# A change to a kernel

A Trainium2 kernel in Tile. Each change is traced through the code before it is run; then its result is given, and at the end why.

## The inputs

From the reference program:

~~~python
D_MODEL = 1024
BATCH = 1
SEQ = 512
DEPTH = 2
N_MIXERS = 2
N_ML_LAYERS = (DEPTH + 1) // 2
N_NSA_LAYERS = DEPTH // 2
RMS_EPS = 1e-6
LN_EPS = 1e-6
NEG_INF = -1e30
ML_INNER = 2 * D_MODEL
ML_HEADS = 4
ML_DH = ML_INNER // ML_HEADS
ML_CONV = 4
ML_QKV_BLK = 4
ML_NBLK = ML_INNER // ML_QKV_BLK
ML_CHUNK = 64
NSA_HEADS = 16
NSA_GROUPS = 4
NSA_HPG = NSA_HEADS // NSA_GROUPS
NSA_DK = 64
NSA_DV = 64
NSA_INNER = NSA_HEADS * NSA_DV
NSA_PROJ = NSA_HEADS * NSA_DK + 6 * NSA_GROUPS * NSA_DK + NSA_INNER + 3 * NSA_HEADS
ROPE_DIM = NSA_DK // 4
ROPE_THETA = 500000.0
CMP_BLOCK = 32
CMP_STRIDE = 16
CMP_HIDDEN = 2 * NSA_DK
SEL_BLOCK = 64
SEL_TOPK = 16
SEL_LOCAL = 2
SEL_FORCE = 1e9
SEL_Q_BLOCK = 16
WINDOW = 512
WIN_Q_BLOCK = 128
DEPTH_2 = 1
RWKV_HEAD_DIM = 64
RWKV_HEADS = D_MODEL // (2 * RWKV_HEAD_DIM)
RWKV_WIDTH = RWKV_HEADS * RWKV_HEAD_DIM
DECAY_LORA = 64
ICLR_LORA = 64
GATE_LORA = 128
GN_EPS = 64e-5
N_DIR = 2
DA_HEAD_DIM = 64
DA_V_DIM = 2 * DA_HEAD_DIM
def setup_inputs(seed=0):
    out = dict(first_inputs(seed))
    for name, value in second_inputs(seed + 1).items():
        if name != "x":
            out[name + "_2"] = value
    return out
def setup_inputs(seed=0):
    import zlib
    import numpy as np
    out = dict(_drawn_inputs(seed))
    spreads = {}
    factors = {'ml_ln_w': 4.722,
     'ml_skip': 7.352,
     'nsa_norm': 8.0,
     'nsa_b_gate': 8.0,
     'rwkv_w2_2': 8.0,
     'rwkv_a2_2': 6.936,
     'rwkv_k_k_2': 4.12,
     'rwkv_k_a_2': 2.784,
     'rwkv_ln_w_2': 4.015,
     'rwkv_ln_b_2': 34.817,
     'da_lk2_2': 5.39,
     'da_subln_w_2': 3.091,
     'norm_ple_2': 30.781}
    for name, (base, spread) in spreads.items():
        noise = np.random.default_rng([zlib.crc32(name.encode()), seed]).standard_normal(out[name].shape)
        drawn = base * np.exp(spread * noise) if base else spread * noise
        out[name] = __import__('jax').numpy.asarray(drawn.astype(out[name].dtype))
    for name, factor in factors.items():
        out[name] = (out[name] * factor).astype(out[name].dtype)
    return out
~~~

## The kernel

This version passes the check below. Parts that the changes do not touch are left out, as marked.

~~~python
import math
from contextlib import ExitStack
import numpy as np
import concourse.bass as bass
import concourse.tile as tile
from concourse import mybir
F32 = mybir.dt.float32
F32R = mybir.dt.float32r
AF = mybir.ActivationFunctionType
OP = mybir.AluOpType
AX = mybir.AxisListType
S = 512
# ... lines 13 to 54 left out
def prepare(I):
    A = {}
    I = {k: np.asarray(v) for k, v in I.items()}
# ... lines 58 to 103 left out
    t = np.arange(S)
    A["pT"] = I["p_2"][0, 0].T.reshape(2, 128, S)
    ang = t[:, None].astype(np.float32) * (np.float32(500000.0) ** (-np.arange(0, 16, 2, dtype=np.float32) / np.float32(16)))
    cs, sn = np.cos(ang).T, np.sin(ang).T
    rope = np.zeros((2, 128, S), np.float32)
# ... lines 109 to 129 left out
OUT_SHAPE = (8, 128, S)
# ... lines 131 to 141 left out
def _free(ap):
    n = 1
    for d in ap.shape[1:]:
        n *= d
    return n
class Issue:
# ... lines 148 to 154 stand in the diff
        n = _free(out)
        if op.startswith("dma"):
# ... lines 157 to 165 left out
        aps = sum(hasattr(x, "tensor") for x in list(a) + list(k.values()))
        if kind == "act":
            return 60 + 0.84 * n + (180 if k.get("accum_out") is not None else 0) + (90 if aps > 2 else 0)
        if kind == "pool":
            if op == "tensor_tensor":
                return 300 + 165 * n if OP.pow in a else 60 + 2.27 * n
            return 60 + {"tensor_scalar": 3.9, "tensor_copy": 3.45}.get(op, 0.5) * n
# ... lines 173 to 179 left out
    def at(self, name, kind):
        t, by = self.w.get(name, (0.0, kind))
        return t if by == kind else t + (300.0 if kind == "pe" else 130.0)
    def note(self, kind, op, a, k, r=None):
        aps = [x for x in a if hasattr(x, "tensor")]
        out = [k["out"] if "out" in k else aps.pop(0)]
        if k.get("accum_out") is not None:
            out.append(k["accum_out"])
# ... lines 188 to 191 left out
        for x in out:
            t = max(t, self.at(x.tensor.name, kind), self.r.get(x.tensor.name, 0.0))
        e = t + self.cost(kind, op, a, k, out[0])
        self.clk[kind] = e
        if LOG is not None:
            LOG.append((r, kind, op, t, e, self.label, [x.tensor.name for x in out], [x.tensor.name for x in aps]))
        if op.startswith("dma"):
            kind = "dma"
            e += 2000 + out[0].shape[0] * _free(out[0]) * 4 / 180.0
        for x in out:
            n = x.tensor.name
            self.w[n] = max(self.w.get(n, (0.0, 0))[0], e), kind
        for x in aps:
            n = x.tensor.name
            self.r[n] = max(self.r.get(n, 0.0), e)
    def spawn(self, gen, prio):
        self.n += 1
        self.parts.append([prio, self.n, gen, ()])
# ... lines 210 to 221 left out
    def run(self, done=None):
        while self.parts and not (done and done()):
            now = self.clk["pe"]
            best = None
            for p in self.parts:
# ... lines 227 to 229 left out
                key = (0, p[0], p[1]) if t <= now + SLACK else (1, t, p[0])
                if best is None or key < best[0]:
                    best = key, p
            assert best, "every part waits"
            p = best[1]
            self.label = p[2].__qualname__ if LOG is not None else ""
            try:
                y = next(p[2])
# ... lines 238 to 250 stand in the diff
        used = len(self.specs)
        self.specs.append(spec)
        self.split(used + ahead)
        self.load(used + ahead + 2)
        return self.q.pop(0)
    def split(self, upto):
        K, nc = self.K, self.K.nc
        while self.cast < min(self.n, upto):
            self.load(self.cast + 1)
            raw = self.raw.pop(0)
            hi = K.whi.tile([128, 1024], F32R, name="whi", tag="whi")
            lo = K.wlo.tile([128, 1024], F32R, name="wlo", tag="wlo")
            if len(self.hist) >= 3:
                nc.w[hi.tensor.name] = nc.w[lo.tensor.name] = nc.r.get(self.hist[-3], 0.0), "pe"
            self.hist.append(hi.tensor.name)
# ... lines 266 to 268 left out
            self.q.append((hi, lo))
    def load(self, upto):
        K, nc = self.K, self.K.nc
        while self.loaded < min(self.n, upto):
            t = K.wraw.tile([128, 1024], F32, name="wraw", tag="wraw")
            nc.sync.dma_start(t, self.dram[self.loaded])
            self.raw.append(t)
            self.loaded += 1
class Kern:
    def __init__(self, tc, ctx, A):
        self.tc, self.nc, self.A, self.ctx = tc, Issue(tc.nc), A, ctx
        P = lambda **k: ctx.enter_context(tc.tile_pool(**k))
        self.cp = P(name="cp", bufs=1)
        self.wraw = P(name="wraw", bufs=2)
        self.wlo = P(name="wlo", bufs=3)
# ... lines 284 to 291 stand in the diff
        self.cst = self.cp.tile([128, A["cst"].shape[1]], F32, name="cst")
        self.pc = self.cp.tile([128, NPC], F32, name="pc")
# ... lines 294 to 301 left out
        self.ones_r = self.cp.tile([128, 128], F32R, name="ones_r")
        nc.vector.tensor_copy(self.ones_r, self.ones)
# ... lines 304 to 311 stand in the diff
        self.next_norm = lambda m: None
# ... lines 313 to 319 left out
    def t2(self, name, dt=F32):
        return self.tmp.tile([128, S + 8], dt, name=name, tag="T2")[:, 0:S]
    def t2s(self, name, n, dt=F32):
# ... lines 323 to 347 stand in the diff
    def splits(self, name, srcs):
# ... lines 349 to 364 left out
        self.st = {"gain": gain, "h": [], "l": []}
    def norm_tile(self, k, x):
        nc, st = self.nc, self.st
# ... lines 368 to 370 left out
        st["h"].append(hi)
        st["l"].append(lo)
        self.norm_square(k, x)
    def norm_square(self, k, x, eng=None):
        nc, st = self.nc, self.st
# ... lines 376 to 382 left out
    def col_sums(self, p, src, rhs=None):
        rhs = self.ones[:, 0:1] if rhs is None else rhs
        n = rhs.shape[1]
# ... lines 386 to 396 left out
    def rstd(self, eps=1e-6):
        nc, st = self.nc, self.st
# ... lines 399 to 406 left out
        rb = self.t2("rb")
# ... lines 408 to 427 stand in the diff
    nc, A = K.nc, K.A
    K.norm_begin("ml_norm")
    st = K.st
    x0 = K.t2s("x0", 8)
    for k in range(8):
        nc.sync.dma_start(x0[k], A["xT"][k])
        if k == 0:
            K.ws.load(1)
    K.late_consts()
    g = K.t2s("xg", 8)
    for k in range(8):
        nc.vector.tensor_scalar(g[k], x0[k], K.col("ml_norm", k), None, op0=OP.mult)
        st["h"].append(K.t2("x%dh" % k, F32R))
        st["l"].append(K.t2("x%dl" % k, F32R))
        nc.scalar.copy(st["h"][k], g[k])
        if k == 1:
            K.ws.split(1)
# ... lines 445 to 448 left out
    K.spawn(K.rstd(), 0)
# ... lines 450 to 475 left out
    K.spawn(gate_weights(), 1)
    xc, vt, sz, wv, am = {}, {}, {}, {}, {}
    G = K.psa()
    ng = [0]
    def gmm(w, x):
        nc.tensor.matmul(G, w, x, start=(ng[0] == 0), stop=(ng[0] == 63))
# ... lines 482 to 488 stand in the diff
        xcm = xi[:, 8:]
        if c == 0:
            wv[0] = K.t2("wv").rearrange("p (a c) -> p a c", c=128)
            nc.sync.dma_start(wv[0], A["wv"][:, 4 * h:4 * h + 4])
        w = wv[0]
        yield xcm
        hi, lo = K.split2("xi", xcm)
        t = [K.t2("cv%d" % i) for i in range(4)]
        for i in range(4):
            nc.scalar.activation(t[i], xi[:, 5 + i:5 + i + S], AF.Copy, scale=K.col("conv_w", 16 * i + m))
        nc.gpsimd.tensor_tensor(t[0], t[0], t[1], OP.add)
        nc.gpsimd.tensor_tensor(t[2], t[2], t[3], OP.add)
        yield w, lo, wg[0], wg[1]
        pv = K.psb((128, 4, 128))
        for i in range(4):
            nc.tensor.matmul(pv[:, i], xcm[:, 128 * i:128 * i + 128], w[:, c], start=True, stop=True)
        v = vt[m] = K.t2("vt").rearrange("p (i c) -> p i c", c=128)
        nc.scalar.copy(v, pv)
        gx, gc = (w[:, 16 * m:16 * m + 128] for w in (wg[1], wg[0]))
        gmm(gx, hi)
        gmm(gx, lo)
        yield t[2]
        nc.vector.tensor_tensor(t[0], t[0], t[2], OP.add)
        yield t[0]
        y = K.t2("xc")
        nc.scalar.activation(y, t[0], AF.Silu, bias=K.col("conv_b", m))
        yield y
        yh, yl = K.split2("xc", y)
        xc[m] = y
        yield yl
        gmm(gc, yh)
        gmm(gc, yl)
        if c == 3:
            centred(h)
        if ng[0] == 64:
# ... lines 524 to 532 stand in the diff
        w = K.t2s("wqk", 2)
        for n in range(2):
# ... lines 535 to 541 left out
    zdone = [0]
    hdone = [0]
# ... lines 544 to 558 stand in the diff
        nc.scalar.copy(g[0:16], G[0:16])
        K.give(G)
# ... lines 561 to 574 left out
        nc.vector.tensor_tensor_scan(F, K.ones[0:4, 0:1].to_broadcast([4, S]), mn, 0.0, OP.mult, OP.add)
# ... lines 576 to 587 left out
        d = K.dr.tile([8, S], F32, name="grow")
# ... lines 589 to 596 left out
    def decay(h):
        nmb, e2b = K.t2("nmb"), K.t2("e2b")
        nc.sync.dma_start(nmb, gr["d"][h:h + 1].to_broadcast([128, S]))
        nc.sync.dma_start(e2b, gr["d"][4 + h:5 + h].to_broadcast([128, S]))
# ... lines 601 to 609 left out
    def scores(h):
# ... lines 611 to 618 left out
        def keys(c):
# ... lines 620 to 666 left out
    def values(h, sh, sl, e2b):
# ... lines 668 to 756 left out
    K.cos, K.sin = K.t2s("rope", 2)
# ... lines 758 to 785 left out
def begin_nsa(K):
    nc, A = K.nc, K.A
    K.norm_begin("nsa_norm")
    K.xd = K.dr.tile([8, 128, S], F32, name="xd1")
# ... lines 790 to 801 left out
    K.next_norm = final
def stage_nsa(K):
    nc, A, N = K.nc, K.A, K.nsa
    v = nc.vector
    st = K.st
    K.spawn(K.rstd(), 0)
    tri, cany, cpe, cw2 = N["tri"], N["cany"], N["cpe"], N["cw2"]
    cm = N["cmask"].rearrange("p (i c) -> p i c", c=32)
    done = {"pairs": 0, "proj": 0, "branches": 0}
    kc = K.t2("kcmp")[:, 0:128].rearrange("p (g c) -> p g c", c=32)
    vb = K.t2("vblk").rearrange("p (g c) -> p g c", c=128)
    nc.gpsimd.memset(vb, 0.0)
    KH, KL, vv, qq, zz, cmp = {}, {}, {}, {}, {}, set()
    gt = K.small("gate", (128, 4, 16, 3), 1)
    def scaled(ps, name):
        t = K.t2(name)
        v.tensor_tensor(t, ps, st["rb"], OP.mult)
        return t
    project = K.project
    W = "nsa_w_in"
    def conveyor():
        xe = {}
        for n, o in enumerate((1024, 1280)):
            xe[n] = [K.t2("xe").rearrange("p (g t) -> p g t", g=2) for m in range(2)]
            for m in range(2):
                def compressed(ps, n=n, m=m):
# ... lines 828 to 833 left out
                            else:
                                v.tensor_copy(o, i)
# ... lines 836 to 842 stand in the diff
                def keys(ps, b=b, m=m):
                    t = scaled(ps, "k")
                    kr = yield from rope(K, t)
# ... lines 846 to 852 stand in the diff
        for k in range(8):
            if k % 2 == 0:
                wh, wl = K.ws.next([(W, 128 * (k + d), o) for d in range(2) for o in (1792, 1920, 2304, 2432)])
# ... lines 856 to 862 left out
        for i in range(4):
            vv[i] = K.t2("vv")
            nc.scalar.activation(vv[i], pv[i], AF.Copy, scale=st["rt"][:, i:i + 1])
            K.give(pv[i])
        def gates(ps):
            t = K.t2("gl")
            v.tensor_tensor(t[0:48], ps[0:48], st["rb"][0:48], OP.mult)
            a = PCOLS["b_gate"][0]
            nc.scalar.activation(t[0:48], t[0:48], AF.Tanh, bias=N["hb"], scale=0.5)
# ... lines 872 to 879 left out
        hb = K.small("hbg", (128, 1), 1)
# ... lines 881 to 887 stand in the diff
            def query(ps, pr=pr):
# ... lines 889 to 895 stand in the diff
                v.scalar_tensor_tensor(zh, ps, 0.5, st["rb"], op0=OP.mult, op1=OP.mult)
                nc.scalar.activation(th, zh, AF.Tanh)
                nc.gpsimd.tensor_tensor(th, th, zh, OP.mult)
# ... lines 899 to 905 stand in the diff
        w1 = K.t2s("cw1", 4)
# ... lines 907 to 924 left out
        h1, th = K.t2("h1")[:, 0:128], K.t2("h1t")[:, 0:128]
        nc.scalar.activation(th, ph, AF.Tanh, scale=0.5)
        nc.scalar.activation(h1, ph, AF.Copy, scale=0.5)
        v.scalar_tensor_tensor(h1, th, 1.0, h1, op0=OP.add, op1=OP.mult)
# ... lines 929 to 933 left out
        else:
# ... lines 935 to 941 left out
            for e in range(2):
                nc.scalar.copy(vb[32 * e:32 * e + 32, :, 64 * e:64 * e + 64], p[32 * e:32 * e + 32])
# ... lines 944 to 946 left out
    def pair(pr):
        g = pr // 2
        q = qq.pop(pr)
# ... lines 950 to 958 left out
        qr = yield from rope(K, q)
# ... lines 960 to 969 left out
        v.tensor_tensor(rc, rc, gt[:, :, 2 * pr:2 * pr + 2, 0], OP.mult)
        v.tensor_tensor(pc, pc, rc[:, :, :, None].to_broadcast([128, 4, 2, 32]), OP.mult)
        O = {}
        fin = []
        for b in range(2):
            K.spawn(branch(pr, b, qs, O, fin), 10 + pr)
        yield pc, K.free_banks(1)
# ... lines 977 to 979 left out
        pct = K.t2("pct")
# ... lines 981 to 987 stand in the diff
        K.give(O[0])
        yield y
        ys[pr] = K.split2("y", y)
        done["pairs"] += 1
    def branch(pr, b, qs, O, fin):
        g = pr // 2
        yield lambda: done["branches"] < BAHEAD
        done["branches"] += 1
        mb, sw, rc = (K.small(n, (128, 4, 2), 4) for n in ("mb", "sw", "rc"))
        P = {}
        for e in range(2):
            s3, s2, s1 = K.t2s("P", 3)
            P[3, e], P[2, e], P[1, e], P[0, e] = s3, s2[:, 0:384], s1[:, 0:256], s1[:, 256:384]
        yield qs
        def exps(i):
            for e in range(2):
                nc.scalar.activation(P[i, e], P[i, e], AF.Exp, bias=mb[:, i, e:e + 1], scale=-1.0,
                                     accum_out=sw[:, i, e:e + 1])
        for i in (3, 2, 1, 0):
            w = 128 * i + 128
            for e in range(2):
# ... lines 1009 to 1012 left out
                v.tensor_tensor_reduce(out=P[i, e], in0=sc, in1=tri[:, 512 - w:], op0=OP.add, op1=OP.min,
                                       scale=-0.125, scalar=3e38, accum_out=mb[:, i, e:e + 1])
            yield K.room(2)
# ... lines 1016 to 1018 left out
        v.tensor_tensor(rc, rc, gt[:, :, 2 * pr:2 * pr + 2, 1 + b], OP.mult)
        for i, e in ((3, 0), (3, 1), (1, 0), (2, 0), (2, 1), (1, 1), (0, 1), (0, 0)):
            if (i, e) in ((3, 0), (2, 0)):
                nc.scalar.activation(P[i, e], P[i, e], AF.Copy, scale=rc[:, i, e:e + 1])
            elif (i, e) in ((3, 1), (2, 1), (0, 1)):
                v.tensor_scalar(P[i, e], P[i, e], rc[:, i, e:e + 1], None, op0=OP.mult)
            else:
                nc.gpsimd.tensor_scalar(P[i, e], P[i, e], rc[:, i, e:e + 1], None, op0=OP.mult)
        yield P[3, 1], P[0, 0], P[2, 0], K.room(2), lambda: 0 in O
        pts = None
        def pv(j, pts):
# ... lines 1030 to 1036 stand in the diff
                pt = K.psb()[:, 0:L[j]]
                for i in range(j, 4):
                    nc.tensor.transpose(pt[:, 128 * (i - j):128 * (i - j) + 128],
                                        P[i, e][:, 128 * j:128 * j + 128], K.ident)
                s = K.t2("PT")[:, 0:L[j]]
                nc.scalar.copy(s, pt)
                new.append(s)
# ... lines 1044 to 1047 left out
            yield K.room(2)
        yield pts
        pv(3, pts)
        done["branches"] -= 1
        fin.append(b)
    xd = K.xd
    def out():
# ... lines 1055 to 1061 stand in the diff
            for k in range(8):
                if k == 7 and 7 not in ys:
                    yield lambda: 7 in ys
                if k == 7:
                    yield ys[7][1]
# ... lines 1067 to 1072 stand in the diff
        done["out"] = 1
    K.spawn(conveyor(), 30)
    K.spawn(out(), 31)
    nc.run(lambda: "out" in done)
# ... lines 1077 to 1081 left out
def begin_mix(K):
# ... lines 1083 to 1085 left out
    st = K.st
    st["acc"] = [None, None]
    K.xd = K.dr.tile([8, 128, S], F32, name="xd2")
    M = K.mix = {}
    M["smask"] = K.tmp.tile([128, S + 8], F32, name="smask", tag="T2")
    nc.sync.dma_start(M["smask"], A["smask"])
    M["reset"] = K.tmp.tile([128, S + 8], F32, name="reset", tag="T2")
# ... lines 1093 to 1108 left out
    def final(k):
# ... lines 1110 to 1113 left out
        st["h"].append(hi)
        st["l"].append(lo)
# ... lines 1116 to 1123 left out
    K.next_norm = final
def rstd_double(K):
    nc, st = K.nc, K.st
# ... lines 1127 to 1142 left out
    rb = K.t2("rb")
    nc.scalar.copy(rb, K.spread_out(t))
    st["rt1"], st["rt"], st["rb"] = rt[:, 0], rt[:, 1], rb
def stage_mix(K):
    nc, A, MX, st = K.nc, K.A, K.mix, K.st
    v, g, act = nc.vector, nc.gpsimd, nc.scalar
    mm, tr = nc.tensor.matmul, nc.tensor.transpose
    K.spawn(rstd_double(K), 0)
    W = "w_in_2"
    sm = MX["smask"]
    mask = lambda i: sm[:, 64 * i:64 * i + 64]
# ... lines 1154 to 1160 stand in the diff
    def bc(m, n):
        return m[:, None, :].to_broadcast([m.shape[0], n, m.shape[1]])
    def lambdas():
# ... lines 1164 to 1172 left out
        ev["lam"] = True
    def shifted(i, name, done):
        def then(ps):
            up = K.tmp.tile([128, S + 8], F32, name="up", tag="T2")
            v.memset(up[:, 3:4], 0.0)
            v.memset(up[:, 516:517], 0.0)
            v.tensor_tensor(up[:, 4:516], ps, st["rb"], OP.mult)
            yield up
            t = K.t2s("us", 3)
            act.activation(t[0], up[:, 4:516], AF.Copy, scale=c0[:, i:i + 1])
            act.activation(t[1], up[:, 3:515], AF.Copy, scale=K.col("mu_p", i))
            act.activation(t[2], up[:, 5:517], AF.Copy, scale=K.col("mu_n", i))
            g.tensor_tensor(t[0], t[0], t[1], OP.add)
            yield t[0]
            u = K.t2(name)
# ... lines 1188 to 1194 stand in the diff
                act.activation(u, u, AF.Tanh)
            elif name == "g":
                act.activation(u, u, AF.Tanh, scale=0.5)
                v.tensor_scalar(u, u, 0.5, 0.5, op0=OP.mult, op1=OP.add)
            lin[name] = u
        return done
    lora = {}
    def lora_mm(name, d, ct):
        r = slice(0, 128) if d is None else HALF[d]
        ps = K.psb()
# ... lines 1205 to 1212 stand in the diff
        act.activation(ta, lora_mm("a", d, ct), AF.Tanh, bias=hb[:, 8 + 4 * d + ct:8 + 4 * d + ct + 1], scale=0.5)
        yield tw
# ... lines 1215 to 1221 left out
        v.tensor_scalar(kd, ta, ka[:, ct:ct + 1], ka[:, 4 + ct:5 + ct], op0=OP.mult, op1=OP.add)
        g.tensor_tensor(kd, kd, k, OP.mult)
        kds.append(kd)
        v.tensor_scalar(ta, ta, -0.5, -0.5, op0=OP.mult, op1=OP.add)
        yield cs
        P, IP = K.t2("P"), K.t2("IP")
        act.activation(IP, cs, AF.Exp, scale=CDEC)
        act.activation(P, cs, AF.Exp, scale=-CDEC)
# ... lines 1230 to 1244 left out
        ps = K.psb((128, 8, 64))
# ... lines 1246 to 1256 left out
        order = list(range(7)) if d == 0 else list(range(7, 0, -1))
# ... lines 1258 to 1267 left out
        K.spawn(products(d, c64(P), c64(IP), r, kd, Z, LX, AL, E1B, E2), 3)
# ... lines 1269 to 1272 left out
        def mmc(lhs, rhs):
            ps = K.psb((128, 8, 64))
            for c in range(8):
# ... lines 1276 to 1281 stand in the diff
            Dn = c64(Dn)
            yield Dn
            X = c64(K.t2("X"))
            v.tensor_tensor(X, mmc(Nt, Dn), bc(mask(LEV + n), 8), OP.mult)
            yield X
# ... lines 1287 to 1292 stand in the diff
        for hf in range(2):
            ps = K.psb((128, 4, 128))
# ... lines 1295 to 1301 left out
            B.append(K.t2("B").rearrange("p (c l) -> p c l", l=128))
            act.copy(B[hf], ps)
        for hf in range(2):
            yield lambda: len(E1B) == 2
            yield B[hf], E1B[hf]
            for e in range(2):
                h = HALF[e]
                ps = K.psb((128, 4, 128))
# ... lines 1310 to 1315 stand in the diff
        for n, c in enumerate(order):
            nx = c + (1 if d == 0 else -1)
# ... lines 1318 to 1332 left out
        K.give(SQ)
        K.give(Y)
        ev["units"] -= 1
        ev["done"] += 1
        fin.append(d)
    def products(d, P, IP, r, kd, Z, LX, AL, E1B, E2):
        pl = P[:, :, 63:64] if d == 0 else P[:, :, 0:1]
        for e in range(2):
            h = HALF[e]
            for hf in range(2):
# ... lines 1343 to 1345 left out
                v.tensor_tensor(Z[e, hf][h, :, 64 - 64 * e:128 - 64 * e], P[h, q], c64(r)[h, q], OP.mult)
        yield LX[0], LX[1], K.room(2)
# ... lines 1348 to 1374 left out
    def pair(ct):
# ... lines 1376 to 1392 left out
        ps = K.psb((128, 8, 64))
# ... lines 1394 to 1417 left out
        ps = K.psb()
        mm(ps, K.bones, bo, start=True, stop=True)
# ... lines 1420 to 1437 left out
        ps = K.psb((128, 8, 64))
# ... lines 1439 to 1442 left out
        y = K.t2("ya")
        act.activation(c64(y), ps, AF.Identity, bias=K.col("rln_b", ct), scale=K.col("rln_w", ct))
        g.tensor_tensor(y, y, bo, OP.add)
        yield y
        v.tensor_tensor(y, lora_mm("g", None, ct), y, OP.mult)
        ya[ct] = y
        if ct < 3:
            nc.sync.dma_start(yd[4 + ct], y)
    vh, vl, qk = {}, {}, {}
    def da_values():
        yield K.free_banks(4)
        pv = [K.psa() for i in range(4)]
        for k in range(8):
            if k % 2 == 0:
                wh, wl = K.ws.next([(W, 128 * (k + j), 128 * m) for j in range(2) for m in range(23, 27)])
# ... lines 1458 to 1465 left out
        for i in range(4):
            for h in range(4):
                act.activation(t[h][:, i], pv[i][:, 128 * h:128 * h + 128], AF.Copy, scale=st["rt"][:, i:i + 1])
            K.give(pv[i])
        for h in range(4):
            vh[h], vl[h] = K.split2("dv", t[h].rearrange("p i c -> p (i c)"))
    def da_in(h):
        for n, o in ((0, 15), (1, 19)):
            def then(ps, n=n):
                q = K.t2("q")
                v.scalar_tensor_tensor(q, ps, 1.0 if n else 0.125, st["rb"], op0=OP.mult, op1=OP.mult)
                yield q
# ... lines 1478 to 1484 stand in the diff
        yield lambda: (h, 0) in qk and (h, 1) in qk and 3 in vl and "lam" in ev and ev["da"] < 2
        ev["da"] += 1
        qs, ks = qk.pop((h, 0)), qk.pop((h, 1))
        mx, sw, rc = (K.small(n, (128, 4, 2)) for n in ("dmx", "dsw", "drc"))
        yield qs + list(ks[0]) + list(ks[1])
        P = {}
        for i in range(4):
            yield K.room(2)
            for e in range(2):
# ... lines 1494 to 1498 left out
                P[i, e] = K.t2("P")
                act.activation(P[i, e], sc, AF.Exp, bias=mx[:, i, e:e + 1], accum_out=sw[:, i, e:e + 1])
            if i % 2:
# ... lines 1502 to 1506 left out
                for j in (i - 1, i):
                    v.scalar_tensor_tensor(P[j, 0], P[j, 1], sw[:, j, 1:2], P[j, 0], op0=OP.mult, op1=OP.add)
        ev["scored"] += 1
        yield P[3, 0], K.free_banks(1)
        O = K.psa()
        hv = [slice(128 * j, 128 * j + 128) for j in range(4)]
        pts = None
        for j in range(4):
            yield K.room(1)
            b = slice(128 * j, 128 * j + 128)
            pt = K.psb()
            for i in range(4):
                tr(pt[:, 128 * i:128 * i + 128], P[i, 0][:, b], K.ident)
            new = K.split2("PT", pt)
            if pts:
                yield pts
                K.mm3(O, vh[h][:, hv[j - 1]], vl[h][:, hv[j - 1]], *pts, j == 1, False)
            pts = new
        yield pts
        K.mm3(O, vh[h][:, hv[3]], vl[h][:, hv[3]], *pts, False, True)
        sq = K.t2("sq")
        act.activation(sq, O, AF.Square)
# ... lines 1529 to 1543 left out
        v.scalar_tensor_tensor(t, O, lam[:, 5:6], rs, op0=OP.mult, op1=OP.mult)
        K.give(O)
        nc.sync.dma_start(yd[h], t)
        yb[h] = True
        ev["da"] -= 1
    def da_rest():
        for h in range(1, 4):
            yield lambda: ev["scored"] == h
            yield from da_in(h)
    def gate(n, m):
        def then(ps):
            t = K.t2("gz")
            v.tensor_tensor(t, ps, st["rb"], OP.mult)
            yield t
# ... lines 1558 to 1567 stand in the diff
            yield lambda: len(ya) >= ct - CAHEAD
# ... lines 1569 to 1575 stand in the diff
                yield from da_values()
                yield from da_in(0)
# ... lines 1578 to 1588 stand in the diff
    def branch_out(w, y, then):
        gt = {}
        for m in range(2):
            gt[m] = K.t2("gt")
            nc.sync.dma_start(gt[m], gd[(8 if w[:2] == "da" else 0) + m])
        for m in range(8):
            if m % 2 == 0:
                wh, wl = K.ws.next(wtile(w, 128 * m, 0, 4) + wtile(w, 128 * m + 128, 0, 4))
            if m < 6:
                gt[m + 2] = K.t2("gt")
                nc.sync.dma_start(gt[m + 2], gd[(8 if w[:2] == "da" else 0) + m + 2])
# ... lines 1600 to 1605 left out
            then(m, gt.pop(m))
    def back(n):
        t = K.t2s("yin", 4)
        for k in range(4):
            if n and k == 3:
                t[k] = ya[k]
# ... lines 1612 to 1614 left out
    def merge_b():
        yield lambda: len(yb) == 4 and ev["gates"] == 16
        t = back(0)
        yield t
        y = K.splits("yb", t)
        yield y[3][1]
        yield from branch_out("da_w_o_2", y, lambda m, t: mg.append(t))
        K.spawn(merge_a(), 40)
    def merge_a():
        yield lambda: len(ya) == 4
        t, rs1 = back(1), K.spread(st["rt1"])
        y = K.splits("ya", t[:3])
        yield ya[3]
        y.append(K.split2("ya", ya[3]))
        yield y[3][1]
        mh = {}
        def then(m, t):
            g.tensor_tensor(t, t, mg[m], OP.add)
            if m:
                mh[m - 1] = K.split2("m", mg[m - 1])
            mg[m] = t
        yield from branch_out("rwkv_w_o_2", y, then)
        mh[7] = K.split2("m", mg[7])
        rb1 = K.t2("rb")
        act.copy(rb1, K.spread_out(rs1))
        K.begin_next()
        for m in range(8):
# ... lines 1642 to 1645 left out
            wh, wl = K.ws.next(wtile("w_out_2", 128 * m))
# ... lines 1647 to 1653 left out
        ev["out"] = True
    K.xd_mix = K.xd
    load_rope(K)
    K.spawn(lambdas(), 2)
# ... lines 1658 to 1663 stand in the diff
def begin_ffn(K):
    K.norm_begin("norm_ffn")
    K.next_norm = lambda k: K.norm_tile(k, K.x[k])
def stage_ffn(K):
    nc, st = K.nc, K.st
    v = nc.vector
    K.spawn(K.rstd(), 0)
    done = []
    def conveyor():
        for f in range(2):
            a = {}
            for m in range(16):
                def hidden(ps, a=a, m=m):
                    t = K.t2("ff")
                    v.scalar_tensor_tensor(t, ps, 0.0, st["rb"], op0=OP.max, op1=OP.mult)
                    yield t
# ... lines 1680 to 1691 stand in the diff
                    if k not in a:
                        yield lambda: k in a
                    if m == 0:
                        yield a[k][1]
# ... lines 1696 to 1701 stand in the diff
        done.append(True)
    K.spawn(conveyor(), 5)
    nc.run(lambda: done)
# ... lines 1705 to 1709 left out
    K.ple = K.splits("p", p)
    K.next_norm = lambda k: K.norm_tile(k, K.x[k])
def stage_ple(K):
    nc, st = K.nc, K.st
    v = nc.vector
    K.spawn(K.rstd(), 0)
    pp, done = [], []
    def conveyor():
        for m in range(8):
            if m % 4 == 0:
                wh, wl = K.ws.next([("w_ple_proj_2", 128 * k, 128 * (m + i)) for i in range(4) for k in range(2)])
# ... lines 1721 to 1724 left out
            pp.append(K.t2("pp"))
# ... lines 1726 to 1728 left out
        for m in range(8):
            def gated(ps, m=m):
                t = K.t2("pg")
                v.tensor_tensor(t, ps, st["rb"], OP.mult)
                yield t
                nc.scalar.activation(t, t, AF.Tanh, scale=0.5)
                yield t
                v.scalar_tensor_tensor(t, t, 1.0, pp[m], op0=OP.add, op1=OP.mult)
# ... lines 1737 to 1743 stand in the diff
def begin_out(K):
    nc = K.nc
    K.st = {}
    K.scaled = K.t2s("out", 8)
    def final(k):
        K.norm_square(k, K.x[k])
        nc.scalar.activation(K.scaled[k], K.x[k], AF.Copy, scale=K.col("norm_fin", k))
    K.next_norm = final
def stage_out(K):
    nc, st = K.nc, K.st
    K.spawn(K.rstd(), 0)
    nc.run(lambda: "rb" in st)
    for k in range(8):
        (nc.gpsimd if k in (1, 4) else nc.vector).tensor_tensor(K.scaled[k], K.scaled[k], st["rb"], OP.mult)
    K.x = K.scaled
STAGES = [stage_ml, stage_nsa, stage_mix, stage_ffn, stage_ple, stage_out]
BEGIN = {"nsa": begin_nsa, "mix": begin_mix, "ffn": begin_ffn, "ple": begin_ple, "out": begin_out}
def build(tc, A, out):
    with ExitStack() as ctx:
        K = Kern(tc, ctx, A)
        K.next_norm = lambda m: None
# ... lines 1765 to 1771 left out
    return K.ws.specs
def kernel(**inputs):
    import concourse.bacc as _bacc
    import concourse.tile as _tile
    from concourse import mybir as _mybir
    from concourse.bass_utils import run_bass_kernel_spmd as _run
    nc = _bacc.Bacc("TRN2", target_bir_lowering=False, num_devices=1)
    arrays = prepare(inputs)
    shapes = {n: a.shape for n, a in arrays.items()}
    shapes["ws"] = (NW, 128, 1024)
# ... lines 1782 to 1785 left out
    arrays["ws"] = weight_stream({k: np.asarray(v) for k, v in inputs.items()}, specs)
    r = _run(nc, [{"in_" + n: a for n, a in arrays.items()}], core_ids=[0])
    y = r.results[0]["out"].reshape(D, S)
    return np.ascontiguousarray(y.T)[None]
~~~

## The check

Each version is built for the chip and then run in the instruction-level simulator with its race detector on. The run must end, and the outputs must be finite and agree with the reference within bounds. A version can fail by a data race, a semaphore race, a deadlock, NaN or inf, wrong values, a read of memory that it has not written, or a refusal by the build. The simulator fills memory that was never written with NaN and refuses most reads of bytes that still belong to an earlier tile. Tile gives a tile its slot at its first write; tiles of one tag take their slots in the order in which the code first writes them, while other ready work may be reordered; a deadlock over slots is found when the kernel is built. The race detector takes semaphore waits and drains, with what follows from them, as order. Queue order serves between TensorE's matmuls and transposes, except in the row-tile case below; on another engine it does not order a compute instruction's write after an earlier compute instruction's read, whatever the distance. It also counts as data races, when nothing orders them, two engines on one PSUM bank and 32-partition quadrant, reads included; two matmuls from different row tiles of one tiling mode into one bank and quadrant; and two Pool instructions in which different Q7 cores both read or both write the same 16 partitions, the cores being counted from each operand's start partition. A wait on an engine's compute instruction covers its earlier compute instructions. Most reads of SBUF or PSUM bytes last written under another tensor's name are refused, padding included.

## Change 1, to the kernel above

~~~diff
--- before.py
+++ after.py
@@ -148,7 +148,7 @@
     def __init__(self, nc):
         self.clk = {"pe": 0.0, "dve": 0.0, "act": 0.0, "pool": 0.0, "sp": 0.0}
         self.w, self.r = {}, {}
-        self.parts, self.n, self.label = [], 0, ""
+        self.parts, self.n, self.label, self.after = [], 0, "", None
         for name, kind in (("tensor", "pe"), ("vector", "dve"), ("scalar", "act"), ("gpsimd", "pool"), ("sync", "sp")):
             setattr(self, name, Engine(self, getattr(nc, name), kind))
     def cost(self, kind, op, a, k, out):
@@ -238,13 +238,17 @@
                 p[3] = y if isinstance(y, (list, tuple)) else (() if y is None else (y,))
             except StopIteration:
                 self.parts.remove(p)
+            self.after()
 SLACK = -150.0
+GRAN = 2
+RESERVE = 2
 ZAHEAD = 12
 LOG = None
 class Stream:
     def __init__(self, K, dram):
         self.K, self.dram, self.n = K, dram, dram.shape[0]
         self.loaded = self.cast = 0
+        self.busy = False
         self.raw, self.q, self.specs, self.hist = [], [], [], []
     def next(self, spec, ahead=3):
         K, nc = self.K, self.K.nc
@@ -284,8 +288,7 @@
         self.whi = P(name="whi", bufs=3)
         self.tmp = P(name="tmp", bufs=NT2)
         self.sm = P(name="sm", bufs=2)
-        self.pa = P(name="pa", bufs=4, space=bass.MemoryType.PSUM)
-        self.pb = P(name="pb", bufs=4, space=bass.MemoryType.PSUM)
+        self.ps = P(name="ps", bufs=1, space=bass.MemoryType.PSUM)
         self.dr = P(name="dr", bufs=1, space=bass.MemoryType.DRAM)
         nc = self.nc
         self.spawn = nc.spawn
@@ -304,8 +307,10 @@
         self.mhalf = self.cp.tile([128, 16], F32, name="mhalf")
         nc.vector.memset(self.mhalf, -0.5)
         self.ws = Stream(self, A["ws"])
-        self.bhist = []
-        self.banks = [0.0] * 4
+        self.banks = [self.ps.tile([128, S], F32, name="bank%d" % i) for i in range(8)]
+        self.free = {b.tensor.name: 0.0 for b in self.banks}
+        self.step = []
+        nc.after = self.step_done
         self.x = None
         self.st = None
     def begin(self, name):
@@ -323,25 +328,29 @@
         return [self.t2("%s%d" % (name, i), dt) for i in range(n)]
     def small(self, name, shape, bufs=2):
         return self.sm.tile(list(shape), F32, name=name, tag=name, bufs=bufs)
+    def free_banks(self, n):
+        return lambda: sorted(self.free.values())[n - 1] if len(self.free) >= n + RESERVE else False
+    def room(self, n):
+        return lambda: sorted(self.free.values())[n - 1]
+    def psa(self, shape=(128, S)):
+        name = min(self.free, key=self.free.get)
+        self.nc.w[name] = self.free.pop(name), "pe"
+        p = next(b for b in self.banks if b.tensor.name == name)
+        n = 1
+        for d in shape[1:]:
+            n *= d
+        p = p[:, 0:n]
+        return p if len(shape) == 2 else p.rearrange("p (a b) -> p a b", b=shape[2])
     def psb(self, shape=(128, S)):
-        p = self.pb.tile(list(shape), F32, name="psb", tag="b")
-        n = p.tensor.name
-        if len(self.bhist) >= 4:
-            self.nc.w[n] = self.nc.r.get(self.bhist[-4], 0.0) + 250.0, "pe"
-        self.bhist.append(n)
-        return p
-    def room(self, n):
-        return lambda: max([0.0] + [self.nc.r.get(b, 0.0) - 50.0 for b in self.bhist[-4:][:n]])
-    def free_banks(self, n):
-        return lambda: sorted(self.banks)[n - 1] if len(self.banks) >= n else False
-    def psa(self, shape=(128, S)):
-        t = self.banks.pop(self.banks.index(min(self.banks)))
-        p = self.pa.tile(list(shape), F32, name="psa", tag="a")
-        self.nc.w[p.tensor.name] = t, "pe"
+        p = self.psa(shape)
+        self.step.append(p)
         return p
     def give(self, p):
         n = p.tensor.name
-        self.banks.append(max(self.nc.r.get(n, 0.0) + 200.0, self.nc.w[n][0]))
+        self.free[n] = max(self.nc.r.get(n, 0.0) + 200.0, self.nc.w[n][0])
+    def step_done(self):
+        while self.step:
+            self.give(self.step.pop())
     def split(self, hi, lo, src):
         self.nc.scalar.copy(hi, src)
         self.nc.vector.tensor_tensor(lo, src, hi.bitcast(F32), OP.subtract)
@@ -408,20 +417,27 @@
         nc.scalar.copy(rb, self.spread_out(t))
         st["rt"], st["rb"] = rt, rb
     def project(self, spec, then, st=None, prio=1):
-        st, ps = st or self.st, self.psb()
-        self.proj(st, ps, spec)
-        if "rb" in st:
-            self.spawn(then(ps), prio)
-        else:
-            def wait():
+        st = st or self.st
+        yield self.free_banks(1), lambda: not self.ws.busy
+        ps, self.ws.busy = self.psa(), True
+        yield from self.proj(st, ps, spec)
+        self.ws.busy = False
+        def part():
+            if "rb" not in st:
                 yield lambda: "rb" in st
-                yield from then(ps)
-            self.spawn(wait(), 0)
+            g = then(ps)
+            y = next(g)
+            self.give(ps)
+            yield y
+            yield from g
+        self.spawn(part(), prio)
     def proj(self, st, ps, spec):
         wh, wl = self.ws.next(spec)
         for k in range(8):
             b = slice(128 * k, 128 * k + 128)
             self.mm3(ps, wh[:, b], wl[:, b], st["h"][k], st["l"][k], k == 0, k == 7)
+            if k % GRAN == GRAN - 1:
+                yield ()
 def wtile(name, m, k0=0, n=8, width=128):
     return [(name, 128 * k, m, width) for k in range(k0, k0 + n)]
 def stage_ml(K):
@@ -482,7 +498,6 @@
         ng[0] += 1
     def x_post(m, ps):
         h, c = divmod(m, 4)
-        yield lambda: "rb" in st
         xi = K.tmp.tile([128, S + 8], F32, name="xi", tag="T2")
         nc.vector.memset(xi[:, 0:8], 0.0)
         nc.vector.tensor_tensor(xi[:, 8:], ps, st["rb"], OP.mult)
@@ -524,9 +539,7 @@
             K.spawn(gates(), 0)
     def x_conveyor():
         for m in range(16):
-            ps = K.psb()
-            K.proj(st, ps, wtile("ml_w_in", 128 * m))
-            K.spawn(x_post(m, ps), 1)
+            yield from K.project(wtile("ml_w_in", 128 * m), lambda ps, m=m: x_post(m, ps))
             yield lambda: "rb" in st or m < 2
         K.spawn(z_conveyor(), 5)
     def qk_matrix(h):
@@ -544,15 +557,16 @@
     def z_conveyor():
         for m in range(16):
             yield lambda: m < 4 * hdone[0] + ZAHEAD
-            ps = K.psb()
-            K.proj(st, ps, wtile("ml_w_in", 2048 + 128 * m))
-            zh, th = K.t2("zh"), K.t2("zth")
-            nc.vector.scalar_tensor_tensor(zh, ps, 0.5, st["rb"], op0=OP.mult, op1=OP.mult)
-            nc.scalar.activation(th, zh, AF.Tanh)
-            nc.gpsimd.tensor_tensor(th, th, zh, OP.mult)
-            nc.gpsimd.tensor_tensor(zh, th, zh, OP.add)
-            sz[m] = zh
-            zdone[0] += 1
+            def gate(ps, m=m):
+                zh, th = K.t2("zh"), K.t2("zth")
+                nc.vector.scalar_tensor_tensor(zh, ps, 0.5, st["rb"], op0=OP.mult, op1=OP.mult)
+                nc.scalar.activation(th, zh, AF.Tanh)
+                nc.gpsimd.tensor_tensor(th, th, zh, OP.mult)
+                nc.gpsimd.tensor_tensor(zh, th, zh, OP.add)
+                sz[m] = zh
+                zdone[0] += 1
+                yield ()
+            yield from K.project(wtile("ml_w_in", 2048 + 128 * m), gate, st)
     gr = {}
     def gates():
         g = K.t2("g")
@@ -836,7 +850,7 @@
                     if m == 1:
                         K.spawn(compress(n, xe[n]), 2)
                     yield ()
-                project(wtile(W, o + 128 * m), compressed)
+                yield from project(wtile(W, o + 128 * m), compressed)
                 yield lambda: "rb" in st or m < 1
         for b, o in enumerate((1536, 2048)):
             for m in range(2):
@@ -846,7 +860,7 @@
                     yield kr
                     for a in range(2):
                         KH[b, 2 * m + a], KL[b, 2 * m + a] = doubled(K, kr, a)
-                project(wtile(W, o + 128 * m), keys)
+                yield from project(wtile(W, o + 128 * m), keys)
                 yield ()
         yield K.free_banks(4)
         pv = [K.psa() for i in range(4)]
@@ -881,7 +895,7 @@
         a = PCOLS["b_gate"][0]
         v.tensor_scalar(hb, K.pc[:, a:a + 1], 0.5, None, op0=OP.mult)
         N["hb"] = hb[0:48]
-        project(wtile(W, 3584, width=48), gates)
+        yield from project(wtile(W, 3584, width=48), gates)
         yield ()
         for pr in range(8):
             yield lambda: pr <= done["pairs"] + QAHEAD
@@ -889,7 +903,7 @@
                 qq[pr] = scaled(ps, "q")
                 K.spawn(pair(pr), 10 + pr)
                 yield ()
-            project(wtile(W, 128 * pr), query)
+            yield from project(wtile(W, 128 * pr), query)
             yield ()
             def gate(ps, pr=pr):
                 zh, th = K.t2("zh"), K.t2("zt")
@@ -899,7 +913,7 @@
                 nc.gpsimd.tensor_tensor(zh, th, zh, OP.add)
                 zz[pr] = zh
                 yield ()
-            project(wtile(W, 2560 + 128 * pr), gate)
+            yield from project(wtile(W, 2560 + 128 * pr), gate)
             yield ()
         done["proj"] = 1
     def compress(n, xe):
@@ -981,7 +995,7 @@
         nc.scalar.copy(pct[0:64], pt[0:64])
         yield pct
         O[0] = K.psa()
-        nc.tensor.matmul(O[0], vb[0:64, g], pct[0:64], start=True, stop=False, skip_group_check=True)
+        nc.tensor.matmul(O[0], vb[0:64, g], pct[0:64], start=True, stop=True, skip_group_check=True)
         yield lambda: len(fin) == 2 and pr in zz
         y = K.t2("y")
         v.tensor_tensor(y, O[0], zz.pop(pr), OP.mult)
@@ -1030,7 +1044,7 @@
             for e in range(2):
                 nc.tensor.matmul(O[0][64 * e:64 * e + 64, 128 * j:],
                                  vv[j][:, 256 * b + 64 * g:256 * b + 64 * g + 64], pts[e],
-                                 start=False, stop=False, skip_group_check=True)
+                                 start=False, stop=True, skip_group_check=True)
         for j in range(4):
             new = []
             for e in range(2):
@@ -1055,7 +1069,7 @@
         yield lambda: done["proj"] and all(k in ys for k in range(7))
         K.begin_next()
         for m in range(8):
-            ps = K.psb()
+            ps = K.psa()
             wh, wl = K.ws.next(wtile("nsa_w_out", 128 * m))
             x = K.t2("x")
             nc.sync.dma_start(x, xd[m])
@@ -1067,6 +1081,7 @@
                 b = slice(128 * k, 128 * k + 128)
                 K.mm3(ps, wh[:, b], wl[:, b], *ys[k], k == 0, k == 7)
             v.tensor_tensor(x, ps, x, OP.add)
+            K.give(ps)
             K.x[m] = x
             K.next_norm(m)
             yield ()
@@ -1154,7 +1169,7 @@
     INCL, BEF, LEV = 0, 2, 4
     blk8, eye8 = mask(7), sm[:, 512:520]
     c0, hb, ka = MX["c0"], MX["hb"], MX["ka"]
-    lin, rkv, ya, yb, ev = {}, {}, {}, {}, {"gates": 0, "units": 0, "done": 0, "da": 0, "scored": 0}
+    lin, rkv, ya, yb, ev = {}, {}, {}, {}, {"gates": 0, "units": 0, "front": 0, "done": 0, "da": 0, "scored": 0}
     gd = K.dr.tile([16, 128, S], F32, name="gates")
     yd = K.dr.tile([8, 128, S], F32, name="branches")
     lam = K.small("lam", (128, 8), 1)
@@ -1188,7 +1203,7 @@
             v.tensor_tensor(u, t[0], t[2], OP.add)
             yield u
             done(u)
-        K.project(wtile(W, 128 * i), then)
+        yield from K.project(wtile(W, 128 * i), then)
     def lora_in(name):
         def done(u):
             if name == "w":
@@ -1205,8 +1220,9 @@
         mm(ps, lora[ct][r, "wag".index(name)], lin[name][r], start=True, stop=True)
         return ps
     def unit(ct, d, r, k, kk, SV, YT, kds, fin):
-        yield lambda: len(lin) == 3 and ev["units"] < UAHEAD
+        yield lambda: len(lin) == 3 and ev["units"] < UAHEAD and ev["front"] < FRONT
         ev["units"] += 1
+        ev["front"] += 1
         yield lin["w"], lin["a"], lora[ct]
         tw, ta = K.t2("tw"), K.t2("ta")
         act.activation(tw, lora_mm("w", d, ct), AF.Tanh, bias=hb[:, 4 * d + ct:4 * d + ct + 1], scale=0.5)
@@ -1276,6 +1292,8 @@
                 for e in range(2):
                     mm(ps[HALF[e], c], lhs[HALF[e], c], rhs[HALF[e], c], start=True, stop=True)
             return ps
+        if CKPT == 0:
+            ev["front"] -= 1
         for n in range(3):
             Dn = K.t2("Dn")
             v.transpose(out=Dn, in_=Dt.rearrange("p c l -> p (c l)"))
@@ -1287,6 +1305,8 @@
             Dt2 = c64(K.t2("Dt"))
             v.tensor_tensor(Dt2, mmc(X, Dt), Dt, OP.add)
             Dt = Dt2
+        if CKPT == 1:
+            ev["front"] -= 1
         yield lambda: len(E2) == 2
         yield [Dt] + E2
         B = []
@@ -1310,6 +1330,8 @@
                 for i in range(4):
                     mm(ps[:, i], B[hf][h, i], E1B[hf][h, i], start=True, stop=True)
                 v.tensor_tensor(Z[e, hf], ps, Z[e, hf], OP.add)
+        if CKPT == 2:
+            ev["front"] -= 1
         yield Z[1, 1], K.free_banks(2)
         SQ, Y = K.psa((128, 8, 64)), K.psa((128, 8, 64))
         order = range(8) if d == 0 else range(7, -1, -1)
@@ -1478,7 +1500,7 @@
                 q = yield from rope(K, q)
                 yield q
                 qk[h, n] = [(doubled if n else stack)(K, q, e) for e in range(2)]
-            K.project(wtile(W, 128 * (o + h)), then)
+            yield from K.project(wtile(W, 128 * (o + h)), then)
             yield ()
         K.spawn(da_head(h), 20 + h)
     def da_head(h):
@@ -1558,10 +1580,10 @@
             act.activation(t, t, AF.Tanh, scale=0.5)
             nc.sync.dma_start(gd[8 * n + m], t)
             ev["gates"] += 1
-        K.project(wtile(W, 128 * (27 + 8 * n + m)), then)
+        yield from K.project(wtile(W, 128 * (27 + 8 * n + m)), then)
     def conveyor():
         for i, name in ((12, "w"), (13, "a"), (14, "g")):
-            shifted(i, "lin", lora_in(name))
+            yield from shifted(i, "lin", lora_in(name))
             yield lambda: "rb" in st or i < 13
         gs = [(n, m) for m in range(8) for n in range(2)]
         for ct in range(4):
@@ -1569,7 +1591,7 @@
             for n, o in (("k", 4), ("r", 0), ("v", 8)):
                 def done(u, n=n, ct=ct):
                     rkv[n, ct] = u
-                shifted(o + ct, n, done)
+                yield from shifted(o + ct, n, done)
                 yield ()
             K.spawn(pair(ct), 2)
             if ct == 0:
@@ -1578,11 +1600,11 @@
                 K.spawn(da_rest(), 28)
             if ct >= GFROM:
                 for n, m in gs[:GPER]:
-                    gate(n, m)
+                    yield from gate(n, m)
                     yield ()
                 gs = gs[GPER:]
         for n, m in gs:
-            gate(n, m)
+            yield from gate(n, m)
             yield ()
         K.spawn(merge_b(), 40)
     mg = []
@@ -1658,6 +1680,8 @@
     K.spawn(conveyor(), 30)
     nc.run(lambda: "out" in ev)
 UAHEAD = 2
+FRONT = 2
+CKPT = 1
 CAHEAD = 1
 GFROM = 1
 GPER = 5
@@ -1680,12 +1704,12 @@
                     nc.scalar.activation(t, t, AF.Square)
                     yield t
                     a[m] = K.split2("a", t)
-                K.project(wtile("w_ff1_2", 128 * (16 * f + m)), hidden)
+                yield from K.project(wtile("w_ff1_2", 128 * (16 * f + m)), hidden)
                 yield lambda: "rb" in st or m < 2
             if f:
                 K.begin_next()
             for m in range(8):
-                ps = K.psb()
+                ps = K.psa()
                 for k in range(16):
                     if k % 8 == 0:
                         wh, wl = K.ws.next(wtile("w_ff2_2", 128 * m, 16 * f + k))
@@ -1696,6 +1720,7 @@
                     b = slice(128 * (k % 8), 128 * (k % 8) + 128)
                     K.mm3(ps, wh[:, b], wl[:, b], *a[k], k == 0, k == 15)
                 v.tensor_tensor(K.x[m], ps, K.x[m], OP.add)
+                K.give(ps)
                 if f:
                     K.next_norm(m)
                 yield ()
@@ -1737,7 +1762,7 @@
                 v.tensor_tensor(K.x[m], t, K.x[m], OP.add)
                 K.next_norm(m)
                 done.append(m)
-            K.project(wtile("w_ple_gate_2", 128 * m), gated, st)
+            yield from K.project(wtile("w_ple_gate_2", 128 * m), gated, st)
             yield lambda: "rb" in st or m < 2
     K.spawn(conveyor(), 5)
     nc.run(lambda: len(done) == 8)
~~~

### Trace

1. The diff, hunk by hunk.
- `Issue`: new attribute `after`; `run` calls `self.after()` after each generator step. `GRAN`, `RESERVE` and `Stream.busy` are new.
- `Kern`: PSUM pools `pa` and `pb` (4+4 buffers) become pool `ps`, bufs=1, with eight tiles `bank0..bank7` of [128,512] F32. `free` and `step` replace `bhist` and the old `banks`.
- `psa`, `psb`, `give`, `room`, `free_banks` are rewritten, and `step_done` is new.
- `project` and `proj` become generators, and `project` takes its bank by `psa`.
- ML: `x_post` loses its rb wait; the x and z conveyors use `project`.
- NSA: `yield from` at the call sites, `stop=True` on the O matmuls, `out` on `psa`/`give`.
- Mix: `front`, `FRONT`, `CKPT`; `yield from` at the call sites.
- FFN: `psa`/`give` for the second product. PLE: `yield from`.

2. PSUM space. Eight tiles of 512 × 4 = 2048 bytes per partition make 16384 bytes, the full 8 banks. The old pools also took 8 banks. Names differ, as for `cst` and `pc` in the bufs=1 pool `cp`, so each gets its own slot. Closed.

3. Views. `p[:, 0:n]` with shape (128,8,64) gives n = 512, then `rearrange("p (a b) -> p a b", b=64)`; (128,4,128) also gives 512. A two-dimensional shape returns the slice. The printed shapes all fit. Partition counts below 128 would be ignored, but the printed uses slice explicitly (`G[0:16]`, `ps[0:48]`, `pt[0:64]`). Bytes keep one tensor name for the whole kernel, so a read under another name cannot arise here.

4. Ordering when a bank is reused. Formerly a new tile waited for the release of the old one; now a matmul writes a tile whose earlier contents were read by DVE or ACT. Is that write ordered after the read? The tile is one tensor, and dependencies are kept for accesses to it, with any same-bank pair of two engines serialized. PE therefore waits on the reader, and the reader waited on the earlier matmul. The row-tile case follows: `lora_mm` with `HALF[0]`, then another use with `HALF[1]` in the same bank, has the ACT read between them. The Trainium skill's PSUM page makes bank × quadrant the unit to guard, and this covers it.

5. Does any `psb` outlive its step? `step_done` gives it back at the end of the step, so another part could overwrite it. `x_post`: `pv` is filled and copied by `nc.scalar.copy(v, pv)` before the next yield. `branch`: `pt` is transposed into and copied within one pass of e. `da_head`: `pt` goes to `split2` before `yield pts`. `mmc`: its result is consumed in the same expression. `unit`: `ps` goes to `B[hf]` or `Z[e, hf]` without a yield. `out` (`yield ys[7][1]`) and FFN (`yield a[k][1]`), which do yield while accumulating, are moved to `psa` with `give` after the read. The bodies of `rope`, `scores`, `values`, `rstd` and parts of `pair(ct)` are left out.

6. Early release in `project`: `y = next(g)`, then `self.give(ps)`. Every `then` must read ps before its first yield and must yield once.
- `x_post`: `tensor_tensor(xi[:, 8:], ps, ...)` precedes `yield xcm`.
- z `gate`: one read, then `yield ()`.
- `keys` and `query`: `scaled(ps, ...)` first.
- `gates`: reads `ps[0:48]` first.
- `shifted`: `up`, then `yield up`.
- `da_in`: `q`, then `yield q`.
- mix `gate`, `hidden`, `gated`: one read, then `yield t`.
- `compressed`: its opening is left out; `yield ()` is printed.
The removed rb wait of `x_post` reappears as `yield lambda: "rb" in st` in `part`. Closed.

7. Weight buffers. `proj` now yields after every 2 of 8 k, holding `wh, wl` across yields. `whi` and `wlo` have 3 buffers, and `next` splits to used + 3: a call for tile t+1 first writes tile t+3, in t's slot. If another part called `ws.next` in mid-`proj`, t's remaining matmuls would come later in code than the write that needs the slot, which can be a deadlock. Does that happen? Two projecting parts in mix (`conveyor` and `da_rest`) are kept apart by `lambda: not self.ws.busy`. `da_values` does not test busy, but it runs inside `conveyor` at ct = 0, before `K.spawn(da_rest(), 28)`. NSA's value loop is in its own conveyor, and `out` waits for `done["proj"]`. `merge_b` waits for 16 gates and four `yb`, so every projection is past; `merge_a` is spawned at its end. FFN and PLE have one conveyor each. `x_conveyor` spawns `z_conveyor` only when done. ML's output product is left out; it needs the z-gated heads, so overlap is unlikely but not shown.

8. Bank counts. `free_banks(n)` asks for n + 2 free, so two stay free at guarded takes. ML start: G plus projections m = 0, 1, 2 waiting for rb hold 4, leaving 4 for `rstd`. Mix: two units hold SQ and Y (4), two heads hold O (2), together 6, leaving 2; a projection then waits until `len(free) >= 3`. `da_values` needs 6 free: one unit holding 2 allows it, and units finish without it. Steps with two `psb` (`lora_mm` w and a, the B loop, each Z pass) fit in 2.

9. One gap: in NSA `pair`, `K.free_banks(1)` is tested, then `yield pct` intervenes before `O[0] = K.psa()`. Two pairs could both pass at 3 free and leave 1, and then `room(2)`, which indexes `[n - 1]`, would raise. That needs 5 banks held already, meaning about four O banks plus a projection. Pairs are bounded by `pr <= done["pairs"] + QAHEAD`, whose value is left out; a small one keeps this out of reach. Not established as a fault.

10. O accumulation. The first matmul has `start=True` over [128,512]; `pv` has `start=False, stop=True`. The Trainium skill's PSUM page says `last_mm` behaves as flag 0, so the later matmuls still add onto set bits. No other `start=True` touches that bank until `give(O[0])`. G: 16 × 4 = 64 calls, start at 0 and stop at 63. SQ and Y matmuls are left out.

11. Scheduler details. `nc.after = self.step_done` is set in `Kern.__init__`, before any run. `front` goes up once and down once at `CKPT == 1`; with FRONT = UAHEAD = 2 it never binds beyond `units`. `shifted` and mix `gate` are now generators, and all printed callers use `yield from`. Loop variables are bound by `m=m`. z parts spawn in order, so `zdone` still counts in order.

12. SBUF slots of tag T2: interleaving shifts how many are live at once. NT2 and the full live set cannot be formed from the printed lines. The new waits mostly delay work and add no long-lived T2 tile.

13. Weighing. No printed line yields a certain fault. The riskiest new access is the reuse of a bank after the early `give(ps)`; it closes because each `then` reads ps before its first yield and the tile's dependencies order the next matmul. What remains are unprinted places: a `psb` across a yield, bank exhaustion, or a slot deadlock at build. The forecast is that the version passes.

Verdict before the run: it passes the check (chance of passing: 77 in 100).

### Result

The version passed the check.

## Why change 1 passed

A near version deadlocked:

~~~text
DeadlockException: Deadlock detected!
Tile whi_8749 (needed by I-8751, InstTensorCopy from kernel.py::137) is waiting for a slot of tag 'whi' (without tag= or offset=, a tile's tag is its name) of pool 'whi' (bufs=3); all of that tag's slots are held by whi_8523, whi_8557, whi_8700.
Tile wraw_8753 (needed by I-8754, InstDMACopy from kernel.py::137) is waiting for a slot of tag 'wraw' (without tag= or offset=, a tile's tag is its name) of pool 'wraw' (bufs=2); all of that tag's slots are held by wraw_8561, wraw_8704.
If the tiles on a line above must be live at the same time, raise bufs= for their tag or give some of them another tag.
  line 1805, in kernel: with _tile.TileContext(nc) as tc:
~~~

From that version to this one (the hunks that bear on the fault; 6 others are left out):

~~~diff
--- before.py
+++ after.py
@@ -249,4 +249,5 @@
         self.K, self.dram, self.n = K, dram, dram.shape[0]
         self.loaded = self.cast = 0
+        self.busy = False
         self.raw, self.q, self.specs, self.hist = [], [], [], []
     def next(self, spec, ahead=3):
@@ -418,7 +419,8 @@
     def project(self, spec, then, st=None, prio=1):
         st = st or self.st
-        yield self.free_banks(1)
-        ps = self.psa()
+        yield self.free_banks(1), lambda: not self.ws.busy
+        ps, self.ws.busy = self.psa(), True
         yield from self.proj(st, ps, spec)
+        self.ws.busy = False
         def part():
             if "rb" not in st:
~~~

The easiest thing to break was the weight ring, because `proj` now executes `yield ()` after every second `k` while it still holds `wh, wl`. A call of `next` for tile t+1 runs `split(used + ahead)` with `ahead=3`, so it first writes tile t+3, and `whi` has `bufs=3`. That write needs the slot of tile t. If another part makes the call while t's projection is half done, t's remaining matmuls come later in the code than the write that waits for their slot.

The near version had only `yield self.free_banks(1)` before the projection. Its message fits this count: `whi_8523`, `whi_8557` and `whi_8700` fill the three slots as t, t+1 and t+2, and `whi_8749` is t+3. The two held `wraw` tiles and the waiting `wraw_8753` match the look-ahead of `load(used + ahead + 2)`. The message names neither the parts nor the stage; the mix `conveyor` against `da_rest` is likely.

This version adds `lambda: not self.ws.busy`, sets the flag together with `self.psa()`, and clears it only after `yield from self.proj(st, ps, spec)`. Projections therefore cannot interleave. The rule comes from the code's counts and the message.

On a chip. No chip run of this version is shown, and a pass in the simulator leaves that open.

The trace in hindsight. The forecast was right. Step 7 decided it: "a call for tile t+1 first writes tile t+3, in t's slot" recounts correctly from `split(used + ahead)` with three buffers, and the near version's three holders and one waiter agree. The pass settles for this build the doubts over ML's output product (step 7), bank exhaustion between `K.free_banks(1)` and `K.psa()` (step 9) and T2 slots (step 12); a larger `QAHEAD` is not run. Steps 5, 6, 9, 10 and 12 rested partly on left-out lines.

To carry over. When a loop that holds tiles from a prefetching ring gains a yield, count which tile another part's next call would write first, and check that a flag, or the order in which the parts are spawned and wait, keeps that call out until the held tile's last read is issued.
